# A change to a kernel

A Trainium2 kernel in Tile. Each change is traced through the code before it is run; then its result is given, and at the end why.

## The inputs

From the reference program:

~~~python
D_MODEL = 1024
BATCH = 1
SEQ = 256
DEPTH = 2
CHUNK = 64
EPS = 1e-6
F_MIN = 1e-6
DKA = 128
HA = D_MODEL // DKA
WA = HA * DKA
HB = 8
DKB = D_MODEL // HB
DVB = 2 * DKB
WB_QK = HB * DKB
WB_V = HB * DVB
ROPE_BASE = 10000.0
RET_GN_EPS = 1e-5
NC = 64
HC = D_MODEL // NC
WC = HC * NC
W_LORA = 64
A_LORA = 64
RWKV_GN_EPS = 64e-5
C_SHIFT = 3 * WC + 2 * W_LORA + 2 * A_LORA
IN_SIZES = (WA, WA, WA, WA, WA,
            WB_QK, WB_QK, WB_V, WB_V,
            C_SHIFT, WC,
            3 * D_MODEL)
IN_OFFSETS = tuple(int(v) for v in np.cumsum(IN_SIZES)[:-1])
N_IN = int(sum(IN_SIZES))
kernel_name = "hybrid_hgrn2_retention_rwkv7_bidir"
_first_inputs = setup_inputs
_narrow_inputs = setup_inputs
~~~

The reference program's inputs, by name, type and shape:

~~~text
x: float32 [1, 256, 1024]
norm_g: float32 [2, 1024]
w_in: float32 [2, 1024, 18688]
hgrn_lb_logits: float32 [2, 2, 1024]
hgrn_norm_g: float32 [2, 8, 128]
ret_norm_g: float32 [2, 8, 256]
ret_norm_b: float32 [2, 8, 256]
rwkv_mu: float32 [2, 2, 3328]
rwkv_w0: float32 [2, 2, 1024]
rwkv_w_lora_b: float32 [2, 2, 64, 1024]
rwkv_a0: float32 [2, 2, 1024]
rwkv_a_lora_b: float32 [2, 2, 64, 1024]
rwkv_k_k: float32 [2, 1024]
rwkv_k_a: float32 [2, 1024]
rwkv_r_k: float32 [2, 1024]
rwkv_ln_g: float32 [2, 16, 64]
rwkv_ln_b: float32 [2, 16, 64]
w_branch_a: float32 [2, 1024, 1024]
w_branch_b: float32 [2, 2048, 1024]
w_branch_c: float32 [2, 1024, 1024]
w_out: float32 [2, 1024, 1024]
final_norm_g: float32 [1024]
~~~

## The kernel

This version passes the check below. Parts that the changes do not touch are left out, as marked.

~~~python
import math
from contextlib import ExitStack
import concourse.bass as bass
import concourse.tile as tile
from concourse import mybir
from concourse._compat import with_exitstack
F32 = mybir.dt.float32
F32R = mybir.dt.float32r
U32 = mybir.dt.uint32
AF = mybir.ActivationFunctionType
ALU = mybir.AluOpType
AX = mybir.AxisListType
L = 2
D = 1024
T = 256
# ... lines 16 to 23 stand in the diff
          ("a0", 16), ("kk", 8), ("ka", 8), ("rk", 8), ("lng", 8), ("lnb", 8))
PO = {}
_o = 0
for _n, _c in _PCOLS:
    PO[_n] = _o
# ... lines 29 to 42 stand in the diff
    for p in range(8):
        r.append((("rk", p), "w_in", 0, [(11264 + 128 * p, 128), (11264 + 1024 + 128 * p, 128)]))
        r.append((("vg", p), "w_in", 0, [(11264 + 2048 + 128 * p, 128), (14592 + 128 * p, 128)]))
    for p in range(4):
        for n, o in (("aff", 1024), ("afb", 2048), ("aq", 0), ("ai", 3072), ("ag", 4096)):
            r.append(((n, p), "w_in", 0, [(o + 256 * p, 256)]))
    for p in range(4):
        r.append((("bq", p), "w_in", 0, [(5120 + 256 * p, 256)]))
        r.append((("bk", p), "w_in", 0, [(6144 + 256 * p, 256)]))
# ... lines 52 to 65 stand in the diff
for _i, _b in enumerate(_blocks()):
# ... lines 67 to 73 stand in the diff
    wp = ctx.enter_context(tc.tile_pool(name="wp", bufs=1))
    ps = ctx.enter_context(tc.tile_pool(name="ps", bufs=1, space=bass.MemoryType.PSUM))
# ... lines 76 to 82 stand in the diff
    ident = cc("ident")
    eo = CO["eps"][0]
    EPS = {v: C[:, eo + i:eo + i + 1] for i, v in enumerate((1e-6, 1e-12, 1e-5, 64e-5))}
    P_ = []
    for l in range(L):
# ... lines 88 to 93 stand in the diff
    for l in range(L):
        d = keep.tile([128, 26 + 8 + 8 + 32], F32, name=f"dp{l}")
# ... lines 96 to 106 left out
    mx = keep.tile([128, 16], F32, name="lbmx")
    sm = keep.tile([128, 16], F32, name="lbsm")
# ... lines 109 to 114 left out
    for l in range(L):
        V.tensor_mul(lb[:, l], lb[:, l], sm)
    V.tensor_add(lb[:, 1], lb[:, 0], lb[:, 1])
    V.tensor_sub(lb[:, 1], lb[:, 1], lb[:, 0])
# ... lines 119 to 156 stand in the diff
    def sigmoid_of_exp(t):
        G.tensor_scalar(t, t, EMAX, None, op0=ALU.min)
        S.activation(t, t, AF.Ln, bias=1.0)
        S.activation(t, t, AF.Exp, scale=-1.0)
    def rsqrt(o, i, eps, scale=1.0):
        S.activation(o, i, AF.Ln, bias=EPS[eps], scale=scale)
        S.activation(o, o, AF.Exp, scale=-0.5)
    def silu_from(pool, src, shape, tag, tmp, bufs=1, tb=1):
        g = pool.tile(shape, F32, tag=tag, bufs=bufs, name=tag)
        s = pool.tile(shape, F32, tag=tmp, bufs=tb, name=tmp)
        S.activation(s, src, AF.Exp, scale=-1.0)
        S.copy(g, src)
        sigmoid_of_exp(s)
        G.tensor_mul(g, g, s)
        return g
    def norm_T(l, xs, pool):
        ss = pool.tile([128, 2], F32, tag="n_ss", bufs=1, name="n_ss")
        rs = pool.tile([128, 2], F32, tag="n_rs", bufs=1, name="n_rs")
        xn = pool.tile([128, 2, D], F32, tag="n_xn", bufs=1, name="n_xn")
        for t in range(2):
            S.activation(xn[:, t], xs[:, t], AF.Square, accum_out=ss[:, t:t + 1])
        rsqrt(rs, ss, 1e-6, scale=1.0 / D)
# ... lines 179 to 185 stand in the diff
                    PE.transpose(o[:, j, t * 128:(t + 1) * 128], xn[:, t, k * 128:(k + 1) * 128], ident)
            for j in range(2):
# ... lines 188 to 192 left out
    pers = {}
    def c_setup(pool):
        def zero(name, shape):
# ... lines 196 to 216 stand in the diff
        S.activation(t, src, AF.Copy, scale=DP[l][:, ft:ft + 1])
        V.scalar_tensor_tensor(t[:, 1:T], src[:, 0:T - 1], P_[l][:, mu + ft:mu + ft + 1], t[:, 1:T],
                               op0=ALU.mult, op1=ALU.add)
        V.scalar_tensor_tensor(t[:, 0:T - 1], src[:, 1:T], P_[l][:, mu + 26 + ft:mu + 27 + ft], t[:, 0:T - 1],
                               op0=ALU.mult, op1=ALU.add)
        return t
# ... lines 223 to 226 left out
        S.activation(cw, cw, AF.Exp, scale=-2.0)
# ... lines 228 to 230 left out
    def c_prep(l, p, codes, pool):
        st = {}
        pr = P_[l]
# ... lines 234 to 321 stand in the diff
        s1 = dr.tile([4, 8, 32, 32], F32, tag="s1", name="s1")
        for hb in range(4):
            b = hb % 2
            for d in range(2):
                nc.sync.dma_start(s1[hb, 4 * d:4 * d + 4].rearrange("u j i -> j u i"),
                                  Z[d][32 * hb:32 * hb + 32, :, 5, 32 * b:32 * b + 32])
# ... lines 328 to 404 stand in the diff
        of = osum.rearrange("p c t -> p (c t)")
        o = ps.tile([128, 2, 256], F32, tag="c", bufs=PB["c"], name="c_gn")
        PE.matmul(o[:, 0], cc("cent"), of, start=True, stop=True)
        sq = pool.tile([128, T], F32, tag="c_tmp", bufs=3, name="c_sq2")
        S.activation(sq, o[:, 0], AF.Square)
        PE.matmul(o[:, 1], cc("bones"), sq, start=True, stop=True)
        rsqrt(sq, o[:, 1], 64e-5, scale=1.0 / 64)
        V.tensor_mul(of, o[:, 0], sq)
# ... lines 413 to 419 stand in the diff
        ex = pool.tile([128, 2, 2, T], F32, tag="s_0", bufs=1, name="a_ex")
        for d, n in enumerate(("aff", "afb")):
            o = proj(l, (n, p))
            S.activation(ex[:, :, d], o, AF.Exp, scale=-1.0)
        kqs = pool.tile([128, 2, 3, T], F32, tag="a_kq", bufs=1, name="a_kq")
        lf = pool.tile([128, 2, 2, T], F32, tag="s_1", bufs=1, name="a_lf")
        G.tensor_scalar(ex, ex, EMAX, None, op0=ALU.min)
        S.activation(lf, ex, AF.Ln, bias=1.0)
        kk = kqs[:, :, 0:3:2]
        S.activation(kk, lf, AF.Exp, scale=-1.0)
# ... lines 430 to 441 left out
        sq = pool.tile([128, 2, T], F32, tag="s_tmp", bufs=1, name="s_tmp")
        S.activation(sq, pq, AF.Exp, scale=-1.0)
# ... lines 444 to 453 left out
    def a_head(l, hd, le, kq, v, g, pool, ydst):
        bb = pool.tile([128, 514], F32, tag="a_bb", bufs=1, name="a_bb")
        V.tensor_tensor_scan(bb[:, 0:256], cc("r128"), le[:, 0], 0.0, ALU.mult, ALU.add)
        V.tensor_tensor_scan(bb[:, 511:255:-1], cc("r128"), rev(le[:, 1]), 0.0, ALU.mult, ALU.subtract)
        b2 = bb[:, 0:512].rearrange("p (d t) -> p d t", d=2)
        br = bb.rearrange("p (d t) -> p d t", d=2)
        pt = pool.tile([128, 4, 128], F32, tag="s_p", bufs=1, name="a_pt")
        def halves(ap, s):
            return ap.rearrange("p d (n h s) -> p d n h s", h=2, s=s)
        def pairs(e, s):
# ... lines 464 to 470 stand in the diff
        V.tensor_scalar(ng, b2[:, 1, 128:129], -1.0, None, op0=ALU.mult)
        S.activation(e[:, 0, 128:256], b2[:, 0, 128:256], AF.Exp)
        S.activation(e[:, 1, 0:128], b2[:, 1, 0:128], AF.Exp, scale=-1.0)
        S.activation(e[:, 0, 0:128], b2[:, 0, 0:128], AF.Exp, scale=-1.0, bias=b2[:, 0, 127:128])
        S.activation(e[:, 1, 128:256], b2[:, 1, 128:256], AF.Exp, bias=ng)
        sl = pairs(e, 128)
        o = ps.tile([128, 2, 128], F32, tag="ab", bufs=PB["ab"], name="a_p")
# ... lines 478 to 481 left out
        for s in (64, 32, 16, 8):
            n = 128 // s
            e = pool.tile([128, 2, T], F32, tag="s_e", bufs=2, name="a_e")
            e5, b5 = halves(e, s), halves(b2, s)
# ... lines 486 to 490 left out
            o = ps.tile([128, 2, 128], F32, tag="ab", bufs=PB["ab"], name="a_p")
# ... lines 492 to 502 left out
        S.activation(e2, e, AF.Exp, scale=-1.0)
# ... lines 504 to 506 left out
        ks = pool.tile([128, T], F32, tag="a_ks", bufs=1, name="a_ks")
        G.tensor_add(ks, kq[:, 0], kq[:, 2])
        for m, a, b in (("mlt", e2[:, 0], e[:, 0]), ("mgt", e[:, 1], e2[:, 1]), ("ident", ks, kq[:, 1])):
            o = ps.tile([128, 2, 128], F32, tag="ab", bufs=PB["ab"], name="a_p")
            for t in range(2):
                r = slice(128 * t, 128 * t + 128)
                PE.matmul(o[:, t], a[:, r], b[:, r], start=True, stop=True)
            V.copy_predicated(diag, mask(m), o)
        o = ps.tile([128, 2, T], F32, tag="ab", bufs=PB["ab"], name="a_o")
        p4 = pt.rearrange("p (j i) k -> p j (i k)", j=2)
# ... lines 517 to 523 stand in the diff
        c = PO["hg"] + hd
# ... lines 525 to 535 stand in the diff
            S.copy(qk[:, i], proj(l, (n, p)))
# ... lines 537 to 542 left out
        for h in range(2):
            hd = 2 * p + h
            o = proj(l, ("bv", hd), tok=True)
            v = pool.tile([128, 2, T], F32, tag="s_v", bufs=1, name="b_v")
# ... lines 547 to 553 stand in the diff
                PE.matmul(o[:, t], qk[:, 1, h, 128 * t:128 * t + 128], qk[:, 0, h], start=True, stop=True)
            pm = pool.tile([128, 2, T], F32, tag="s_p", bufs=1, name="b_pm")
            V.tensor_mul(pm, o, gt)
            o = ps.tile([128, 2, T], F32, tag="ab", bufs=PB["ab"], name="b_o")
# ... lines 558 to 561 left out
            rs = pool.tile([128, 2], F32, tag="b_rs", bufs=2, name="b_rs")
# ... lines 563 to 570 left out
            o = ps.tile([128, 2, T], F32, tag="ab", bufs=PB["ab"], name="b_t")
# ... lines 572 to 575 left out
            for j in range(2):
                c = 2 * hd + j
                V.tensor_scalar(y[:, j], o[:, j], P_[l][:, PO["rg"] + c:PO["rg"] + c + 1],
# ... lines 579 to 620 stand in the diff
            V.tensor_add(xs[:, :, r], xs[:, :, r], o)
        return xs
    def final_norm(xs, pool):
        gb = pool.tile([128, D], F32, name="f_g")
        nc.sync.dma_start(gb, fng.to_broadcast([128, D]))
        ss = pool.tile([128, 2], F32, name="f_ss")
        rs = pool.tile([128, 2], F32, name="f_rs")
# ... lines 628 to 634 left out
    x_src = x.rearrange("(t p) d -> p t d", p=128)
    for l in range(layers):
        with tc.tile_pool(name=f"np{l}", bufs=1) as npool:
# ... lines 638 to 665 stand in the diff
                x_src = xd
            elif layers == L:
                final_norm(xs, pool)
            else:
# ... lines 670 to 676 stand in the diff
    put("ident", np.eye(128))
    bones = (i[:, None] // 64 == i[None, :] // 64).astype(np.float64)
    put("bones", bones)
    put("cent", np.eye(128) - bones / 64)
    put("ones", np.ones((128, 128)))
    r, j = (i % 64)[:, None], np.arange(64)[None, :]
    put("masku", np.concatenate([r <= j, j < r, r <= j, r < j], 1))
    put("istack", r == j)
    t = np.arange(256)
    put("r128", np.broadcast_to(t % 128 != 0, (128, 256)))
    put("r64", np.broadcast_to(np.arange(512) % 64 != 0, (128, 512)))
    inv = 10000.0 ** (-np.arange(0, 128, 2, dtype=np.float32) / np.float32(128))
    ang = (t.astype(np.float32)[:, None] * inv.astype(np.float32)[None, :]).astype(np.float64).T
    put("cos", np.concatenate([np.cos(ang), np.cos(ang)], 0))
    put("sin", np.concatenate([-np.sin(ang), np.sin(ang)], 0))
    jj, ii = i[:, None], i[None, :]
    for s in (32, 16, 8):
        put(f"m{s}", (jj // (2 * s) == ii // (2 * s)) & (jj // s != ii // s))
    put("mlt", (jj // 8 == ii // 8) & (jj < ii))
    put("mgt", (jj // 8 == ii // 8) & (jj > ii))
    for n, v in enumerate((1e-6, 1e-12, 1e-5, 64e-5)):
        c[:, CO["eps"][0] + n] = v
    ln = np.log1p(-np.exp2(-5.0 - np.arange(8, dtype=np.float64)))
# ... lines 700 to 719 stand in the diff
    for l in range(L):
        parts = {
            "norm_g": a["norm_g"][l], "lb": a["hgrn_lb_logits"].reshape(-1), "hg": a["hgrn_norm_g"][l].reshape(-1),
# ... lines 723 to 727 left out
        for n, c in _PCOLS:
            pp[l, :, PO[n]:PO[n] + c] = tiles(parts[n])
    lora = np.zeros((L, 8, 128, 4, 128), np.float32)
# ... lines 731 to 738 stand in the diff
    import concourse.bacc as _bacc
    import concourse.tile as _tile
# ... lines 741 to 744 left out
    for name, v in _pack(inputs).items():
        v = _np.ascontiguousarray(v)
# ... lines 747 to 753 stand in the diff
~~~

## The check

Each version is built for the chip and then run in the instruction-level simulator with its race detector on. The run must end, and the outputs must be finite and agree with the reference within bounds. A version can fail by a data race, a semaphore race, a deadlock, NaN or inf, wrong values, a read of memory that it has not written, or a refusal by the build. The simulator fills memory that was never written with NaN and refuses most reads of bytes that still belong to an earlier tile. Tile gives a tile its slot at its first write; tiles of one tag take their slots in the order in which the code first writes them, while other ready work may be reordered; a deadlock over slots is found when the kernel is built.

## Change 1, to the kernel above

~~~diff
--- before.py
+++ after.py
@@ -16,8 +16,14 @@
 NIN = 18688
 KT = D // 128
 NBLK = 93
-WS = (3, 2)
-PB = {"pj": 2, "c": 3, "s": 2, "ab": 1}
+WS = (512, 512)
+TOK = ("ai", "bv", "wo")
+PB = {"pj": 3, "c": 3, "s": 1, "ab": 1}
+LA, ZB, YB, SB = 2, 4, 3, 2
+FILL = {-1: ("A0",), 0: ("A1",), 1: ("A2",), 2: ("A3",), 3: ("B0",), 4: ("B1",), 5: ("B2",), 6: ("B3",)}
+FILL = {k: [(n[0], int(n[1])) for n in v] for k, v in FILL.items()}
+RW = (3, 3, 3)
+TG, YR = 3, 1
 KAPPA = math.exp(-0.5)
 EMAX = 1.8e19
 _PCOLS = (("norm_g", 8), ("lb", 32), ("hg", 8), ("rg", 16), ("rb", 16), ("mu", 52), ("w0", 16),
@@ -29,14 +35,16 @@
     _o += _c
 NP = _o
 _CCOLS = (("ident", 128), ("bones", 128), ("cent", 128), ("ones", 128), ("masku", 256), ("istack", 64),
-          ("r128", 256), ("r64", 512), ("cos", 256), ("sin", 256),
-          ("m32", 128), ("m16", 128), ("m8", 128), ("mlt", 128), ("mgt", 128), ("eps", 8))
+          ("r128", 256), ("r64", 512), ("eps", 8), ("hot", 4))
 CO = {}
 _o = 0
 for _n, _c in _CCOLS:
     CO[_n] = (_o, _o + _c)
     _o += _c
 NCST = _o
+for _i, _n in enumerate(("m32", "m16", "m8", "mlt", "mgt")):
+    CO[_n] = (NCST + 128 * _i, NCST + 128 * _i + 128)
+CO["cos"], CO["sin"] = (NCST + 640, NCST + 896), (NCST + 896, NCST + 1152)
 BK = {}
 def _blocks():
     r = [("codes", "w_in", 0, [(11264 + 3072, 256)])]
@@ -52,14 +60,13 @@
         for h in (2 * p, 2 * p + 1):
             r.append((("bv", h), "w_in", 0, [(7168 + 256 * h, 256)]))
             r.append((("bg", h), "w_in", 0, [(9216 + 256 * h, 256)]))
-    for b in range(4):
-        c = 256 * b
-        for m in range(3):
+    for m in range(3):
+        for b in range(4):
+            c = 256 * b
             r.append((("mg", m, b), "w_in", 0, [(15616 + 1024 * m + c, 256)]))
-        r.append((("wa", b), "w_branch_a", 0, [(c, 256)]))
-        r.append((("wb0", b), "w_branch_b", 0, [(c, 256)]))
-        r.append((("wb1", b), "w_branch_b", 1024, [(c, 256)]))
-        r.append((("wc", b), "w_branch_c", 0, [(c, 256)]))
+            for n, w, r0 in ((("wa", "w_branch_a", 0),), (("wb0", "w_branch_b", 0), ("wb1", "w_branch_b", 1024)),
+                             (("wc", "w_branch_c", 0),))[m]:
+                r.append(((n, b), w, r0, [(c, 256)]))
     for b in range(4):
         r.append((("wo", b), "w_out", 0, [(256 * b, 256)]))
     return r
@@ -67,7 +74,7 @@
     BK[_b[0]] = _i
 assert len(BK) == NBLK
 @with_exitstack
-def trunk(ctx: ExitStack, tc, x, wb, pp, lora, cst, gtab, winit, fng, out, parts="ABCT", layers=L, dbg=None):
+def trunk(ctx: ExitStack, tc, x, wb, pp, lora, cst, gtab, fng, out, parts="ABCT", layers=L, dbg=None):
     nc = tc.nc
     V, S, G, PE = nc.vector, nc.scalar, nc.gpsimd, nc.tensor
     keep = ctx.enter_context(tc.tile_pool(name="keep", bufs=1))
@@ -76,7 +83,7 @@
     dr = ctx.enter_context(tc.tile_pool(name="dr", bufs=2, space=bass.MemoryType.DRAM))
     S.preload_act_table_set("natural_log_exp_and_others")
     C = keep.tile([128, NCST], F32, name="cst")
-    nc.sync.dma_start(C, cst)
+    nc.sync.dma_start(C, cst[:, 0:NCST])
     def cc(n):
         a, b = CO[n]
         return C[:, a:b]
@@ -88,6 +95,10 @@
         t = keep.tile([128, NP], F32, name=f"pp{l}")
         nc.sync.dma_start(t, pp[l])
         P_.append(t)
+    turn = {}
+    def ring(pool, shape, dt, tag, n, name):
+        i = turn[tag] = (turn.get(tag, -1) + 1) % n
+        return pool.tile(shape, dt, tag=f"{tag}{i}", bufs=1, name=name)
     h_hi = keep.tile([128, KT, T], F32R, name="h_hi")
     h_lo = keep.tile([128, KT, T], F32R, name="h_lo")
     DP = []
@@ -119,38 +130,38 @@
     V.tensor_sub(lb[:, 0], lb[:, 0], lb[:, 0])
     V.tensor_scalar(omlb, lb, -1.0, 1.0, op0=ALU.mult, op1=ALU.add)
     def load_w(l, key):
-        his, los = [], []
+        W = []
         for h in range(2):
-            raw = wp.tile([128, 4, 256], F32, tag="wr", bufs=4, name="wr")
+            raw = ring(wp, [128, 1024], F32, "wr", RW[0], "wr")
             nc.sync.dma_start(raw, wb[2 * (l * NBLK + BK[key]) + h])
-            hi = wp.tile([128, 4, 256], F32R, tag="wh", bufs=3, name="wh")
+            hi = ring(wp, [128, 1024], F32R, "wh", RW[1], "wh")
             S.copy(hi, raw)
-            lo = wp.tile([128, 4, 256], F32R, tag="wl", bufs=3, name="wl")
+            lo = ring(wp, [128, 1024], F32R, "wl", RW[2], "wl")
             n = WS[h]
             V.tensor_sub(lo[:, 0:n], raw[:, 0:n], hi[:, 0:n].bitcast(F32))
-            if n < 4:
-                G.tensor_sub(lo[:, n:4], raw[:, n:4], hi[:, n:4].bitcast(F32))
-            his += [hi[:, k] for k in range(4)]
-            los += [lo[:, k] for k in range(4)]
-        return his, los
+            if n < 1024:
+                G.tensor_sub(lo[:, n:], raw[:, n:], hi[:, n:].bitcast(F32))
+            W.append((hi, lo))
+        return W
     def feat_mm(o, W, f, h, first=True, last=True):
-        (whi, wlo), (hhi, hlo) = W, h
+        whi, wlo = (t.rearrange("p (k c) -> p k c", c=128) for t in W[f])
+        hhi, hlo = h
         n = 0
         for k in range(KT):
             for a, b in ((whi, hhi), (whi, hlo), (wlo, hhi)):
-                PE.matmul(o, a[k][:, f * 128:(f + 1) * 128], b[:, k, :],
-                          start=(first and n == 0), stop=(last and n == 3 * KT - 1))
+                PE.matmul(o, a[:, k], b[:, k, :], start=(first and n == 0), stop=(last and n == 3 * KT - 1))
                 n += 1
     def tok_mm(o, W, t, h):
-        (whi, wlo), (hhi, hlo) = W, h
+        hhi, hlo = h
         n = 0
         for k in range(KT):
+            whi, wlo = (w.rearrange("p (k c) -> p k c", c=256)[:, k % 4] for w in W[k // 4])
             for a, b in ((hhi, whi), (hlo, whi), (hhi, wlo)):
-                PE.matmul(o, a[:, k, t * 128:(t + 1) * 128], b[k], start=(n == 0), stop=(n == 3 * KT - 1))
+                PE.matmul(o, a[:, k, t * 128:(t + 1) * 128], b, start=(n == 0), stop=(n == 3 * KT - 1))
                 n += 1
     def proj(l, key, tok=False):
         W = load_w(l, key)
-        o = ps.tile([128, 2, 256], F32, tag="pj", bufs=PB["pj"], name="pj")
+        o = ring(ps, [128, 2, 256], F32, "pj", PB["pj"], f"p_{key if key == 'codes' else key[0]}")
         for f in range(2):
             (tok_mm if tok else feat_mm)(o[:, f], W, f, (h_hi, h_lo))
         return o
@@ -179,7 +190,7 @@
         for t in range(2):
             V.tensor_scalar(xn[:, t], xs[:, t], rs[:, t:t + 1], None, op0=ALU.mult)
         for k2 in range(KT // 2):
-            o = ps.tile([128, 2, 256], F32, tag="pj", bufs=PB["pj"], name="pj")
+            o = ring(ps, [128, 2, 256], F32, "pj", PB["pj"], "pj")
             for j in range(2):
                 k = 2 * k2 + j
                 for t in range(2):
@@ -196,21 +207,16 @@
             t = pool.tile(shape, F32, name=name)
             G.memset(t, 0.0)
             pers[name] = t
-        for n in ("KI", "abd", "bbd", "kbd", "vtbd"):
+        for n in ("abd", "bbd", "kbd", "vtbd"):
             zero(n, [128, 4, 128])
         for n in ("w32", "a21"):
             zero(n, [128, 8, 128])
-        for i in range(3):
-            zero(f"qp{i}", [128, 2, 128])
+        zero("qp", [128, 4, 2, 128])
+        zero("W", [128, 8, 32])
         for i in range(2):
-            zero(f"st{i}", [128, 128])
-        G.tensor_copy(pers["KI"][:, :, 64:128], cc("istack")[:, None, :].to_broadcast([128, 4, 64]))
-    cnt = {"qp": 0, "st": 0}
+            zero(f"mk{i}", [128, 3, 2, 128])
     def rev(ap):
         return ap[:, ::-1]
-    def zpair(zc, n):
-        return bass.AP(
-            tensor=zc.tensor, offset=zc.offset, ap=[list(zc.ap[0]), [64, n], [384, 2], [1, 64]])
     def shift(l, src, ft, pool, tag, bufs=1):
         t = pool.tile([128, T], F32, tag=tag, bufs=bufs, name=tag)
         mu = PO["mu"]
@@ -234,88 +240,80 @@
         def col(n, i):
             return pr[:, PO[n] + i:PO[n] + i + 1]
         o1 = proj(l, ("rk", p))
-        r = shift(l, o1[:, 0], p, pool, "c_r")
-        k = shift(l, o1[:, 1], 8 + p, pool, "c_k")
+        r = shift(l, o1[:, 0], p, pool, "c_r", 2)
+        k = shift(l, o1[:, 1], 8 + p, pool, "c_k", 2)
         o2 = proj(l, ("vg", p))
-        v = shift(l, o2[:, 0], 16 + p, pool, "c_v")
-        st["g"] = silu_from(pool, o2[:, 1], [128, T], "c_g", "c_tmp", bufs=2, tb=3)
+        v = shift(l, o2[:, 0], 16 + p, pool, "c_v", LA + 1)
+        st["g"] = silu_from(pool, o2[:, 1], [128, T], "c_g", "c_tmp", bufs=LA + 1, tb=3)
         sq = pool.tile([128, T], F32, tag="c_tmp", bufs=3, name="c_sq")
         S.activation(sq, k, AF.Square, scale=col("kk", p))
-        pk = ps.tile([128, 2, 256], F32, tag="c", bufs=PB["c"], name="c_pk")
-        PE.matmul(pk[:, 0], cc("bones"), sq, start=True, stop=True)
-        rsqrt(sq, pk[:, 0], 1e-12)
+        pk = ps.tile([128, 256], F32, tag="c", bufs=PB["c"], name="c_pk")
+        PE.matmul(pk, cc("bones"), sq, start=True, stop=True)
+        rsqrt(sq, pk, 1e-12)
         nkk = pool.tile([128, T], F32, tag="c_nkk", bufs=1, name="c_nkk")
         V.scalar_tensor_tensor(nkk, k, DP[l][:, 26 + p:27 + p], sq, op0=ALU.mult, op1=ALU.mult)
-        lt = pool.tile([128, 4, 128], F32, tag="c_lt", bufs=1, name="c_lt")
+        lt = pool.tile([128, 4, 128], F32, tag="c_uu", bufs=1, name="c_lt")
         nc.sync.dma_start(lt, lora[l, p])
-        xw = pool.tile([128, 4, T], F32, tag="c_xw", bufs=1, name="c_xw")
+        xs = pool.tile([128, 2, 520], F32, tag="c_xw", bufs=1, name="c_xw")
+        xw = [xs[:, i, 0:512].rearrange("p (d t) -> p d t", d=2) for i in range(2)]
         for i in range(2):
             o = ps.tile([128, 2, 256], F32, tag="c", bufs=PB["c"], name="c_lo")
             for d in range(2):
                 PE.matmul(o[:, d], lt[:, 2 * i + d], codes[i], start=True, stop=True)
             for d in range(2):
                 c = 42 + 16 * i + 8 * d + p
-                S.activation(xw[:, 2 * i + d], rev(o[:, d]) if d else o[:, d], AF.Exp, scale=-1.0, bias=DP[l][:, c:c + 1])
-        sigmoid_of_exp(xw)
+                S.activation(xw[i][:, d], rev(o[:, d]) if d else o[:, d], AF.Exp, scale=-1.0, bias=DP[l][:, c:c + 1])
+        sigmoid_of_exp(xs[:, :, 0:512])
         ep = pool.tile([128, 2, T], F32, tag="c_ep", bufs=1, name="c_ep")
-        V.tensor_tensor_scan(ep.rearrange("p d t -> p (d t)"), cc("r64"), xw[:, 0:2].rearrange("p d t -> p (d t)"),
+        V.tensor_tensor_scan(ep.rearrange("p d t -> p (d t)"), cc("r64"), xs[:, 0, 0:512],
                              0.0, ALU.mult, ALU.add)
-        em = pool.tile([128, 8, 65], F32, tag="c_em", bufs=1, name="c_em")
+        em = xs[:, 0].rearrange("p (c t) -> p c t", t=65)
         G.memset(em[:, :, 0:1], 1.0)
         S.activation(em[:, :, 1:65], ep.rearrange("p d (c t) -> p (d c) t", t=64), AF.Exp, scale=-KAPPA)
         S.activation(ep, ep, AF.Exp, scale=KAPPA)
-        a = xw[:, 2:4]
+        a = xw[1]
         uu = pool.tile([128, 2, T], F32, tag="c_uu", bufs=1, name="c_uu")
         V.tensor_scalar(uu, a, col("ka", p), DP[l][:, 34 + p:35 + p], op0=ALU.mult, op1=ALU.add)
-        us = pool.tile([128, T], F32, tag="c_tmp", bufs=3, name="c_us")
+        us = pool.tile([128, T], F32, tag="c_bon", bufs=LA + 1, name="c_us")
         V.tensor_add(us, uu[:, 0], rev(uu[:, 1]))
         rkk = pool.tile([128, T], F32, tag="c_tmp", bufs=3, name="c_rkk")
         V.scalar_tensor_tensor(rkk, r, col("rk", p), k, op0=ALU.mult, op1=ALU.mult)
         G.tensor_mul(us, us, rkk)
-        PE.matmul(pk[:, 1], cc("bones"), us, start=True, stop=True)
-        bon = pool.tile([128, T], F32, tag="c_bon", bufs=1, name="c_bon")
-        V.tensor_mul(bon, pk[:, 1], v)
-        st["bon"] = bon
-        KI, abd, bbd, kbd, vtbd = (pers[n] for n in ("KI", "abd", "bbd", "kbd", "vtbd"))
+        st["us"] = us
+        abd, bbd, kbd = (pers[n] for n in ("abd", "bbd", "kbd"))
         for d in range(2):
             V.tensor_mul(uu[:, d], uu[:, d], rev(k) if d else k)
-        G.tensor_mul(xw[:, 2:4], a, ep)
-        Z, vb = [], []
+        V.tensor_mul(uu, uu, ep)
+        G.tensor_mul(a, a, ep)
+        Z = []
         for d in range(2):
-            z = pool.tile([128, 4, 9, 64], F32, tag="c_Z", bufs=4, name="c_Z")
+            z = pool.tile([128, 4, 9, 64], F32, tag="c_Z", bufs=ZB, name="c_Z")
             Z.append(z)
             def ch(ap):
                 return (rev(ap) if d else ap).rearrange("p (c t) -> p c t", t=64)
             emd = em[:, 4 * d:4 * d + 4]
-            V.tensor_mul(KI[:, :, 0:64], uu[:, d].rearrange("p (c t) -> p c t", t=64),
-                         ep[:, d].rearrange("p (c t) -> p c t", t=64))
+            kd = uu[:, d].rearrange("p (c t) -> p c t", t=64)
             V.tensor_mul(z[:, :, 4], ch(nkk), emd[:, :, 0:64])
             V.tensor_mul(z[:, :, 1], ch(r), emd[:, :, 1:65])
             G.tensor_mul(z[:, :, 7], cc("istack")[:, None, :].to_broadcast([128, 4, 64]),
                          emd[:, :, 64:65].to_broadcast([128, 4, 64]))
-            aed = xw[:, 2 + d].rearrange("p (c t) -> p c t", t=64)
+            aed = a[:, d].rearrange("p (c t) -> p c t", t=64)
             for h in range(2):
                 q = slice(64 * h, 64 * h + 64)
                 V.scalar_tensor_tensor(bbd[q, :, q], ch(nkk)[q], -1.0, aed[q], op0=ALU.mult, op1=ALU.mult)
-                S.copy(kbd[q, :, q], KI[q, :, 0:64])
+                S.copy(kbd[q, :, q], kd[q])
                 S.copy(abd[q, :, q], z[q, :, 4])
-                S.copy(vtbd[q, :, q], ch(v)[q])
-            o = ps.tile([128, 4, 128], F32, tag="c", bufs=PB["c"], name="c_vt")
-            for c in range(4):
-                PE.transpose(o[:, c], vtbd[:, c], ident)
-            t = pool.tile([128, 4, 128], F32, tag="c_vb", bufs=3, name="c_vb")
-            S.copy(t, o)
-            vb.append(t)
             for c in range(4):
                 o = ps.tile([128, 8, 64], F32, tag="c", bufs=PB["c"], name="c_p1")
                 PE.matmul(o[:, 2:5], bbd[:, c], z[:, c, 1:8:3], start=True, stop=True)
-                PE.matmul(o[:, 1:7:5], abd[:, c], KI[:, c].rearrange("p (b k) -> p b k", k=64), start=True, stop=True)
+                PE.matmul(o[:, 1], abd[:, c], kd[:, c], start=True, stop=True)
+                PE.matmul(o[:, 6], abd[:, c], cc("istack"), start=True, stop=True)
                 PE.matmul(o[:, 0:6:5], kbd[:, c], z[:, c, 1:8:6], start=True, stop=True)
                 V.tensor_mul(z[:, c, 0:6].rearrange("p (a b) k -> p a b k", b=3)[:, :, 0:3:2],
                              o[:, 0:4].rearrange("p (a b) k -> p a b k", b=2),
                              cc("masku").rearrange("p (a b k) -> p a b k", a=2, b=2))
                 S.copy(z[:, c, 4:9:2], o[:, 4:7])
-        st["Z"], st["vb"] = Z, vb
+        st["Z"], st["v"] = Z, v
         return st
     def c_solve(l, p, st, pool):
         Z = st["Z"]
@@ -328,77 +326,114 @@
         M = pool.tile([128, 32, 32], F32, tag="c_M", bufs=1, name="c_M")
         for q in range(4):
             nc.sync.dma_start(M[32 * q:32 * q + 32], s1.rearrange("h u j i -> (h u) j i"))
-        G.memset(M.rearrange("p j i -> p (j i)")[:, 0:1024:33], 1.0)
-        W = pool.tile([128, 8, 32], F32, tag="c_W", bufs=1, name="c_W")
-        nc.sync.dma_start(W, winit.rearrange("p (c i) -> p c i", i=32))
-        for i in range(1, 32):
-            n = i // 4 + 1
-            tp = pool.tile([128, 8, 32], F32, tag="c_tp", bufs=2, name="c_tp")
-            V.tensor_mul(tp[:, 0:n, 0:i + 1], W[:, 0:n, 0:i + 1],
-                         M[:, None, 0:i + 1, i].to_broadcast([128, n, i + 1]))
-            V.tensor_reduce(W[:, 0:n, i], tp[:, 0:n, 0:i + 1], axis=AX.X, op=ALU.add)
+        W = pers["W"]
+        m, w = M.rearrange("p j i -> p (j i)"), W.rearrange("p c i -> p (c i)")
+        G.memset(m[:, 0:1024:33], 1.0)
+        def at(t, o, *dims):
+            return bass.AP(tensor=t.tensor, offset=t.offset + o, ap=[list(t.ap[0])] + [list(x) for x in dims])
+        tp = pool.tile([128, 8, 4, 4], F32, tag="c_tq", bufs=1, name="c_tp")
+        t4 = tp[:, :, 0]
+        V.tensor_mul(t4[:, :, 0:2], at(m, 34, (132, 8), (33, 2)), at(m, 1, (132, 8), (33, 2)))
+        x31, x20 = at(m, 35, (132, 8), (1, 1)), at(m, 2, (132, 8), (1, 2))
+        V.tensor_add(x31, x31, t4[:, :, 1:2])
+        V.tensor_mul(t4[:, :, 2:4], at(m, 35, (132, 8), (32, 2)), at(m, 1, (132, 8), (1, 2)))
+        V.tensor_add(t4[:, :, 1:2], t4[:, :, 2:3], t4[:, :, 3:4])
+        V.tensor_add(x20, x20, t4[:, :, 0:2])
+        V.tensor_mul(tp, at(m, 0, (132, 8), (1, 4), (32, 4)), cc("hot")[:, None, None, :].to_broadcast([128, 8, 4, 4]))
+        V.tensor_reduce(at(w, 0, (36, 8), (1, 4)), tp, axis=AX.X, op=ALU.add)
+        for n in range(1, 8):
+            j = 4 * n
+            tp = pool.tile([128, n, 4, j], F32, tag="c_tq", bufs=1, name="c_tq")
+            sm = pool.tile([128, n, 4], F32, tag="c_ts", bufs=1, name="c_ts")
+            V.tensor_mul(tp, W[:, 0:n, None, 0:j].to_broadcast([128, n, 4, j]),
+                         M[:, 0:j, j:j + 4].rearrange("p j i -> p i j")[:, None].to_broadcast([128, n, 4, j]))
+            V.tensor_reduce(sm, tp, axis=AX.X, op=ALU.add)
+            V.tensor_mul(tp[:, :, :, 0:4], sm[:, :, None, :].to_broadcast([128, n, 4, 4]),
+                         M[:, j:j + 4, j:j + 4].rearrange("p j i -> p i j")[:, None].to_broadcast([128, n, 4, 4]))
+            V.tensor_reduce(W[:, 0:n, j:j + 4], tp[:, :, :, 0:4], axis=AX.X, op=ALU.add)
         s2 = dr.tile([32, 8, 4, 32], F32, tag="s2", name="s2")
         for q in range(4):
             nc.sync.dma_start(s2[:, :, q], W[32 * q:32 * q + 32])
         st["s2"] = s2
     def c_scan(l, p, st, pool, ydst):
-        Z, vb, s2 = st["Z"], st["vb"], st["s2"]
+        Z, v, s2 = st["Z"], st["v"], st["s2"]
         s2v = s2.rearrange("(h u) c q i -> h (c q) u i", h=4)
-        w, a = pers["w32"], pers["a21"]
+        w, a, vtbd, qp = pers["w32"], pers["a21"], pers["vtbd"], pers["qp"]
         for hb in range(4):
             nc.sync.dma_start(w[32 * hb:32 * hb + 32, :, 32 * hb:32 * hb + 32], s2v[hb])
         for h in range(2):
             for d in range(2):
                 G.tensor_scalar(a[64 * h:64 * h + 32, 4 * d:4 * d + 4, 64 * h + 32:64 * h + 64],
                                 Z[d][64 * h:64 * h + 32, :, 5, 32:64], 1.0, None, op0=ALU.mult)
-        oc = [ps.tile([128, 4, 128], F32, tag="s", bufs=PB["s"], name="c_oc") for d in range(2)]
+        half = (slice(0, 64), slice(64, 128))
+        vb = []
+        for d in range(2):
+            vd = (rev(v) if d else v).rearrange("p (c t) -> p c t", t=64)
+            for q in half:
+                S.copy(vtbd[q, :, q], vd[q])
+            o = ps.tile([128, 4, 128], F32, tag="c", bufs=PB["c"], name="c_vt")
+            for c in range(4):
+                PE.transpose(o[:, c], vtbd[:, c], ident)
+            t = pool.tile([128, 4, 128], F32, tag="c_vb", bufs=2, name="c_vb")
+            S.copy(t, o)
+            vb.append(t)
+        def bank(n):
+            return ps.tile([128, 4, 128], F32, tag="c", bufs=PB["c"], name=n)
+        def two(ap):
+            return ap.rearrange("p c (b k) -> p c b k", k=64)
+        rh = [Z[d][:, :, 2:9:6] for d in range(2)]
+        y, t, mt = [], [], []
+        for d in range(2):
+            o = bank("c_o1")
+            for c in range(4):
+                PE.matmul(o[:, c], w[:, 4 * d + c], rh[d][:, c], start=True, stop=True)
+            y.append(pool.tile([128, 4, 128], F32, tag="c_y", bufs=YB, name="c_y"))
+            S.copy(y[d], o)
+        for d in range(2):
+            o = bank("c_o2")
+            for c in range(4):
+                PE.matmul(o[:, c], a[:, 4 * d + c], y[d][:, c], start=True, stop=True)
+            t.append(pool.tile([128, 4, 128], F32, tag="c_y", bufs=YB, name="c_t"))
+            V.tensor_add(two(t[d]), two(o), rh[d])
+        for d in range(2):
+            z, mk = Z[d], pers[f"mk{d}"]
+            o = bank("c_o3")
+            for c in range(4):
+                PE.matmul(o[:, c], w[:, 4 * d + c], t[d][:, c], start=True, stop=True)
+            for q in half:
+                (V.tensor_copy if q.start else S.copy)(qp[q, :, :, q], two(o[q]))
+            ox, oy = bank("c_ox"), bank("c_oy")
+            for c in range(4):
+                PE.matmul(ox[:, c], qp[:, c, 0], z[:, c, 3:5], start=True, stop=True)
+            for c in range(1, 4):
+                PE.matmul(oy[:, c], qp[:, c, 1], z[:, c, 3:5], start=True, stop=True)
+            for q in half:
+                V.tensor_add(mk[q, :, 0, q], ox[q, 0:3, 64:128], z[q, 0:3, 6])
+                V.tensor_add(mk[q, 1:3, 1, q], oy[q, 1:3, 64:128], z[q, 1:3, 7])
+            m = pool.tile([128, 2, 4, 64], F32, tag="c_y", bufs=YB, name="c_mt")
+            V.tensor_add(m[:, 0], ox[:, :, 0:64], z[:, :, 0])
+            V.tensor_add(m[:, 1, 1:4], oy[:, 1:4, 0:64], z[:, 1:4, 1])
+            mt.append(m)
+        oc = [ps.tile([128, 4, 64], F32, tag="s", bufs=PB["s"], name="c_oc") for d in range(2)]
         sb = [None, None]
         for c in range(4):
             for d in range(2):
-                u = 4 * d + c
-                o = ps.tile([128, 512], F32, tag="c", bufs=PB["c"], name="c_p2")
-                rh = Z[d][:, c, 2:9:6]
-                rb = Z[d][:, c, 3:5]
-                PE.matmul(o[:, 0:128], w[:, u], rh, start=True, stop=True)
-                y = pool.tile([128, 128], F32, tag="c_y", bufs=2, name="c_y")
-                S.copy(y, o[:, 0:128])
-                PE.matmul(o[:, 128:256], a[:, u], y, start=True, stop=True)
-                t = pool.tile([128, 128], F32, tag="c_t", bufs=2, name="c_t")
-                V.tensor_add(t.rearrange("p (b k) -> p b k", k=64), o[:, 128:256].rearrange("p (b k) -> p b k", k=64), rh)
-                PE.matmul(o[:, 0:128], w[:, u], t, start=True, stop=True)
-                qp = pers[f"qp{cnt['qp'] % 3}"]
-                cnt["qp"] += 1
-                for h in range(2):
-                    q = slice(64 * h, 64 * h + 64)
-                    i = o[q, 0:128].rearrange("p (a b) -> p a b", a=2)
-                    if h:
-                        S.copy(qp[q, :, q], i)
-                    else:
-                        V.tensor_copy(qp[q, :, q], i)
-                mm = pool.tile([128, 256], F32, tag="c_mm", bufs=2, name="c_mm")
-                PE.matmul(o[:, 256:384], qp[:, 0], rb, start=True, stop=True)
-                n = 1
+                mk = pers[f"mk{d}"]
+                PE.matmul(oc[d][:, c], vb[d][:, c], mt[d][:, 0, c], start=True, stop=(c == 0))
                 if c:
-                    PE.matmul(o[:, 384:512], qp[:, 1], rb, start=True, stop=True)
-                    n = 2
-                V.tensor_add(mm.rearrange("p (a b k) -> p a b k", a=2, b=2)[:, 0:n],
-                             o[:, 256:512].rearrange("p (a b k) -> p a b k", a=2, b=2)[:, 0:n], zpair(Z[d][:, c], n))
-                PE.matmul(oc[d][:, c], vb[d][:, c], mm[:, 0:128], start=True, stop=(c == 0))
+                    PE.matmul(oc[d][:, c], sb[d], mt[d][:, 1, c], start=False, stop=True)
+                if c == 3:
+                    continue
+                o = ps.tile([128, 128], F32, tag="c", bufs=PB["c"], name="c_st")
+                PE.matmul(o, mk[:, c, 0], vb[d][:, c], start=True, stop=(c == 0))
                 if c:
-                    PE.matmul(oc[d][:, c], sb[d], mm[:, 128:256], start=False, stop=True)
-                if c < 3:
-                    s_ = pers[f"st{cnt['st'] % 2}"]
-                    cnt["st"] += 1
-                    for h in range(2):
-                        q = slice(64 * h, 64 * h + 64)
-                        if h:
-                            S.copy(s_[q, q], oc[d][q, c, 64:128])
-                        else:
-                            V.tensor_copy(s_[q, q], oc[d][q, c, 64:128])
-                    o2 = ps.tile([128, 128], F32, tag="c", bufs=PB["c"], name="c_st")
-                    PE.transpose(o2, s_, ident)
-                    sb[d] = pool.tile([128, 128], F32, tag="c_sb", bufs=2, name="c_sb")
-                    S.copy(sb[d], o2)
+                    PE.matmul(o, mk[:, c, 1], sb[d], start=False, stop=True)
+                sb[d] = pool.tile([128, 128], F32, tag="c_sb", bufs=SB, name="c_sb")
+                (S.copy if d else V.tensor_copy)(sb[d], o)
+        bon = st["us"]
+        o = ps.tile([128, 256], F32, tag="c", bufs=PB["c"], name="c_pb")
+        PE.matmul(o, cc("bones"), bon, start=True, stop=True)
+        V.tensor_mul(bon, o, v)
         osum = pool.tile([128, 4, 64], F32, tag="c_os", bufs=1, name="c_os")
         S.copy(osum, oc[0][:, :, 0:64])
         V.tensor_add(osum, osum, oc[1][:, ::-1, 63::-1])
@@ -413,7 +448,7 @@
         pr = P_[l]
         G.tensor_scalar(of, of, pr[:, PO["lng"] + p:PO["lng"] + p + 1], pr[:, PO["lnb"] + p:PO["lnb"] + p + 1],
                         op0=ALU.mult, op1=ALU.add)
-        G.tensor_add(of, of, st["bon"])
+        G.tensor_add(of, of, bon)
         G.tensor_mul(of, of, st["g"])
         nc.sync.dma_start(ydst[:, p], of)
     def a_pair(l, p, pool, ydst):
@@ -464,7 +499,7 @@
             sl = pool.tile([128, 2, T], F32, tag="a_sl", bufs=2, name="a_sl")
             e5, k5, s5 = halves(e, s), halves(kq, s), halves(sl, s)
             G.tensor_mul(s5[:, :, :, 0], k5[:, 0:2, :, 0], e5[:, :, :, 0])
-            G.tensor_mul(s5[:, ::-1, :, 1], k5[:, 1:3, :, 1], e5[:, :, :, 1])
+            V.tensor_mul(s5[:, ::-1, :, 1], k5[:, 1:3, :, 1], e5[:, :, :, 1])
             return sl
         e = pool.tile([128, 2, T], F32, tag="s_e", bufs=2, name="a_e")
         ng = pool.tile([128, 1], F32, tag="a_ng", bufs=2, name="a_ng")
@@ -517,7 +552,7 @@
         for t in range(2):
             PE.matmul(o[:, 0], v[:, t], p4[:, t], start=(t == 0), stop=(t == 1))
         y = pool.tile([128, T], F32, tag="a_y", bufs=1, name="a_y")
-        rs = pool.tile([128, T], F32, tag="a_rs", bufs=1, name="a_rs")
+        rs = pool.tile([128, T], F32, tag="a_ks", bufs=1, name="a_rs")
         S.activation(rs, o[:, 0], AF.Square)
         PE.matmul(o[:, 1], cc("ones"), rs, start=True, stop=True)
         rsqrt(rs, o[:, 1], 1e-6, scale=1.0 / 128)
@@ -525,11 +560,18 @@
         V.scalar_tensor_tensor(y, o[:, 0], P_[l][:, c:c + 1], rs, op0=ALU.mult, op1=ALU.mult)
         G.tensor_mul(y, y, g)
         nc.sync.dma_start(ydst[:, hd], y)
+    only = {}
+    def for_a(pool):
+        only["A"] = t = pool.tile([128, 640], F32, tag="ab_c", bufs=1, name="a_c")
+        nc.sync.dma_start(t, cst[:, NCST:NCST + 640])
+    def for_b(pool):
+        only["B"] = t = pool.tile([128, 2, T], F32, tag="ab_c", bufs=1, name="b_c")
+        nc.sync.dma_start(t, cst[:, NCST + 640:NCST + 1152].rearrange("p (a t) -> p a t", a=2))
     def mask(n):
-        return cc(n).bitcast(U32)[:, None, :].to_broadcast([128, 2, 128])
+        a, b = CO[n]
+        return (C[:, a:b] if a < NCST else only["A"][:, a - NCST:b - NCST]).bitcast(U32)[:, None, :].to_broadcast([128, 2, 128])
     def b_pair(l, p, pool, ydst):
-        c4 = cc("cos")[:, None, :].to_broadcast([128, 4, T])
-        s4 = cc("sin")[:, None, :].to_broadcast([128, 4, T])
+        c4, s4 = (only["B"][:, i:i + 1].to_broadcast([128, 4, T]) for i in range(2))
         qk = pool.tile([128, 2, 2, T], F32, tag="s_0", bufs=1, name="b_z")
         sw = pool.tile([128, 2, 2, T], F32, tag="s_1", bufs=1, name="b_sw")
         for i, n in enumerate(("bq", "bk")):
@@ -547,7 +589,7 @@
             S.copy(v, o)
             o = proj(l, ("bg", hd))
             g = silu_from(pool, o, [128, 2, T], "s_g", "s_tmp")
-            gt = pool.tile([128, 2, T], F32, tag="s_q", bufs=1, name="b_gt")
+            gt = pool.tile([128, 2, T], F32, tag="a_sl", bufs=2, name="b_gt")
             nc.sync.dma_start(gt, gtab[hd].rearrange("p (j i) -> p j i", j=2))
             o = ps.tile([128, 2, T], F32, tag="ab", bufs=PB["ab"], name="b_s")
             for t in range(2):
@@ -579,42 +621,47 @@
                                 P_[l][:, PO["rb"] + c:PO["rb"] + c + 1], op0=ALU.mult, op1=ALU.add)
             G.tensor_mul(y, y, g)
             nc.sync.dma_start(ydst[:, 2 * hd:2 * hd + 2], y)
-    def load_y(src, pool, n):
-        raw = pool.tile([128, KT, T], F32, tag="yr", bufs=1, name="yr")
-        nc.sync.dma_start(raw, src)
+    def load_y(src, early, pool, n):
         hi = pool.tile([128, KT, T], F32R, name=f"yh{n}")
-        S.copy(hi, raw)
         lo = pool.tile([128, KT, T], F32R, name=f"yl{n}")
-        V.tensor_sub(lo, raw, hi.bitcast(F32))
+        for k in range(0, KT, 4):
+            raw = early.tile([128, 4, T], F32, tag="yr", bufs=YR, name="yr")
+            nc.sync.dma_start(raw, src[:, k:k + 4])
+            S.copy(hi[:, k:k + 4], raw)
+            V.tensor_sub(lo[:, k:k + 4], raw, hi[:, k:k + 4].bitcast(F32))
         return hi, lo
-    def tail(l, ya, yb, yc, x_src, pool):
-        Y = [load_y(ya, pool, 0), load_y(yb[:, 0:8], pool, 1), load_y(yb[:, 8:16], pool, 2), load_y(yc, pool, 3)]
-        xs = pool.tile([128, 2, D], F32, name="t_xs")
-        nc.sync.dma_start(xs, x_src)
-        m_hi = pool.tile([128, KT, T], F32R, name="m_hi")
-        m_lo = pool.tile([128, KT, T], F32R, name="m_lo")
-        for b in range(4):
-            acc = pool.tile([128, 2, T], F32, tag="t_acc", bufs=2, name="t_acc")
-            for m in range(3):
+    def tail(l, ya, yb, yc, x_src, early, pool):
+        acc = [early.tile([128, 2, T], F32, name=f"t_acc{b}") for b in range(4)]
+        Y, xs = [], None
+        for m in range(3):
+            br = ((("wa", 0),), (("wb0", 1), ("wb1", 2)), (("wc", 3),))[m]
+            for b in range(4):
                 o = proj(l, ("mg", m, b))
-                g = pool.tile([128, 2, T], F32, tag="t_g", bufs=2, name="t_g")
+                g = early.tile([128, 2, T], F32, tag="t_g", bufs=TG, name="t_g")
                 S.activation(g, o, AF.Exp, scale=-1.0)
                 sigmoid_of_exp(g)
+                if b == 0:
+                    Y += [load_y(src, early, pool if m else early, n) for src, n in (((ya, 0),), ((yb[:, 0:8], 1), (yb[:, 8:16], 2)), ((yc, 3),))[m]]
                 o = [ps.tile([128, 256], F32, tag="c", bufs=PB["c"], name="t_o") for f in range(2)]
-                br = ((("wa", b), 0),) if m == 0 else ((("wb0", b), 1), (("wb1", b), 2)) if m == 1 else ((("wc", b), 3),)
                 for i, (key, y) in enumerate(br):
-                    W = load_w(l, key)
+                    W = load_w(l, (key, b))
                     for f in range(2):
                         feat_mm(o[f], W, f, Y[y], first=(i == 0), last=(i == len(br) - 1))
                 for f in range(2):
-                    V.tensor_mul((g if m else acc)[:, f], o[f], g[:, f])
+                    V.tensor_mul((g if m else acc[b])[:, f], o[f], g[:, f])
                 if m:
-                    G.tensor_add(acc, acc, g)
-            S.copy(m_hi[:, 2 * b:2 * b + 2], acc)
-            V.tensor_sub(m_lo[:, 2 * b:2 * b + 2], acc, m_hi[:, 2 * b:2 * b + 2].bitcast(F32))
+                    G.tensor_add(acc[b], acc[b], g)
+                if m == 2:
+                    if b == 0:
+                        xs = pool.tile([128, 2, D], F32, name="t_xs")
+                        nc.sync.dma_start(xs, x_src)
+                        m_hi = pool.tile([128, KT, T], F32R, name="m_hi")
+                        m_lo = pool.tile([128, KT, T], F32R, name="m_lo")
+                    S.copy(m_hi[:, 2 * b:2 * b + 2], acc[b])
+                    V.tensor_sub(m_lo[:, 2 * b:2 * b + 2], acc[b], m_hi[:, 2 * b:2 * b + 2].bitcast(F32))
         for b in range(4):
             W = load_w(l, ("wo", b))
-            o = ps.tile([128, 2, 256], F32, tag="pj", bufs=PB["pj"], name="pj")
+            o = ring(ps, [128, 2, 256], F32, "pj", PB["pj"], "pj")
             for t in range(2):
                 tok_mm(o[:, t], W, t, (m_hi, m_lo))
             r = slice(256 * b, 256 * b + 256)
@@ -638,28 +685,34 @@
             xs = npool.tile([128, 2, D], F32, name="xs")
             nc.sync.dma_start(xs, x_src)
             norm_T(l, xs, npool)
-        with tc.tile_pool(name=f"mx{l}", bufs=1) as pool:
+        with tc.tile_pool(name=f"mx{l}", bufs=1) as pool, tc.tile_pool(name=f"ab{l}", bufs=1, side="right") as abp:
             ya, yb, yc = (dbg.get("y" + n) if dbg else dr.tile([128, w, T], F32, tag="y" + n, name="y" + n)
                           for n, w in (("a", 8), ("b", 16), ("c", 8)))
             if "C" in parts:
                 c_setup(pool)
                 codes = c_codes(l, pool)
             st = {}
-            for p in range(-2, 8):
+            for p in range(-LA, 8):
                 if "C" in parts:
                     if p >= 0:
                         c_scan(l, p, st.pop(p), pool, yc)
-                    if p + 2 < 8:
-                        st[p + 2] = c_prep(l, p + 2, codes, pool)
-                        c_solve(l, p + 2, st[p + 2], pool)
-                if "A" in parts and 0 <= p < 4:
-                    a_pair(l, p, pool, ya)
-                if "B" in parts and p >= 4:
-                    b_pair(l, p - 4, pool, yb)
+                    if p + LA < 8:
+                        st[p + LA] = c_prep(l, p + LA, codes, pool)
+                        c_solve(l, p + LA, st[p + LA], pool)
+                for n, i in FILL.get(p, ()):
+                    if n in parts:
+                        if n == "A":
+                            if i == 0:
+                                for_a(abp)
+                            a_pair(l, i, abp, ya)
+                        else:
+                            if i == 0:
+                                for_b(abp)
+                            b_pair(l, i, abp, yb)
         if "T" not in parts:
             continue
-        with tc.tile_pool(name=f"tl{l}", bufs=1) as pool:
-            xs = tail(l, ya, yb, yc, x_src, pool)
+        with tc.tile_pool(name=f"te{l}", bufs=1, side="right", reuse_waits="tile") as early, tc.tile_pool(name=f"tl{l}", bufs=1, reuse_waits="tile") as pool:
+            xs = tail(l, ya, yb, yc, x_src, early, pool)
             if l + 1 < layers:
                 xd = dr.tile([128, 2, D], F32, tag="xd", name="xd")
                 nc.sync.dma_start(xd, xs)
@@ -670,7 +723,7 @@
                 nc.sync.dma_start(out.rearrange("(t p) d -> p t d", p=128), xs)
 def _consts():
     import numpy as np
-    c = np.zeros((128, NCST), np.float32)
+    c = np.zeros((128, NCST + 1152), np.float32)
     def put(n, a):
         c[:, CO[n][0]:CO[n][1]] = a
     i = np.arange(128)
@@ -700,20 +753,20 @@
     dist = np.abs(np.arange(256)[:, None] - t[None, :])
     g = np.exp(dist[None] * ln[:, None, None]) * 128.0 ** -0.5
     g = g.reshape(8, 2, 128, 256).transpose(0, 2, 1, 3).reshape(8, 128, 512).astype(np.float32)
-    ci = np.arange(256)[None, :]
-    winit = ((ci % 32) == 4 * (ci // 32) + (i // 32)[:, None]).astype(np.float32)
-    return c, np.ascontiguousarray(g), winit
+    put("hot", (i // 32)[:, None] == np.arange(4)[None, :])
+    return c, np.ascontiguousarray(g)
 def _pack(inputs):
     import numpy as np
     a = {k: np.asarray(v) for k, v in inputs.items()}
-    wb = np.empty((L * NBLK, 2, 128, 4, 256), np.float32)
+    wb = np.empty((L * NBLK, 2, 128, 1024), np.float32)
     for l in range(L):
         for n, (key, mat, r0, cols) in enumerate(_blocks()):
-            o = 0
-            for c0, w in cols:
-                m = a[mat][l, r0:r0 + 1024, c0:c0 + w].reshape(2, 4, 128, w)
-                wb[l * NBLK + n, :, :, :, o:o + w] = m.transpose(0, 2, 1, 3)
-                o += w
+            m = np.concatenate([a[mat][l, r0:r0 + 1024, c0:c0 + w] for c0, w in cols], 1)
+            if key[0] in TOK:
+                m = m.reshape(2, 4, 128, 256).transpose(0, 2, 1, 3)
+            else:
+                m = m.reshape(8, 128, 2, 128).transpose(2, 1, 0, 3)
+            wb[l * NBLK + n] = m.reshape(2, 128, 1024)
     def tiles(v):
         return v.reshape(-1, 128).T
     pp = np.empty((L, 128, NP), np.float32)
@@ -731,8 +784,8 @@
     for i, n in enumerate(("rwkv_w_lora_b", "rwkv_a_lora_b")):
         for d in range(2):
             lora[:, :, 64 * d:64 * d + 64, 2 * i + d] = a[n][:, d].reshape(L, 64, 8, 128).transpose(0, 2, 1, 3)
-    c, g, wi = _consts()
-    return {"x": a["x"].reshape(T, D), "wb": wb.reshape(-1, 128, 4, 256), "pp": pp, "lora": lora, "cst": c, "gtab": g, "winit": wi,
+    c, g = _consts()
+    return {"x": a["x"].reshape(T, D), "wb": wb.reshape(-1, 128, 1024), "pp": pp, "lora": lora, "cst": c, "gtab": g,
             "fng": a["final_norm_g"].reshape(1, D)}
 def kernel(**inputs):
     import numpy as _np
@@ -747,7 +800,7 @@
         arrays[f"in_{name}_dram"] = v
         args.append(nc.dram_tensor(f"in_{name}_dram", v.shape, _mybir.dt.from_np(v.dtype), kind="ExternalInput").ap())
     args.append(nc.dram_tensor("out_0_dram", (T, D), _mybir.dt.float32, kind="ExternalOutput").ap())
-    with _tile.TileContext(nc) as tc:
+    with _tile.TileContext(nc, schedule_with_timeline_sim=True) as tc:
         trunk(tc, *args)
     r = _run(nc, [arrays], core_ids=[0])
     return r.results[0]["out_0_dram"].reshape(1, T, D)
~~~

### Trace

1. The diff, in order.
   - Constants: `PB` becomes pj 3, c 3, s 1, ab 1; `WS`, `FILL`, `RW`, `SB=3`, `YB=4` arrive.
   - Constants table: masks, cos and sin move behind `NCST`; `hot` is added.
   - `_blocks`: merge blocks are ordered by m.
   - `ring`: one tag per slot, for pj, wr, wh, wl.
   - `load_w`/`feat_mm`/`tok_mm`: weights become `[128,1024]`, per f or per k half.
   - `c_setup`: `KI` and `st` go; `qp`, `W`, `mk` come.
   - `c_prep`: `lt` on tag `c_uu`, `em` laid over `xs[:,0]`, `us` kept on `c_bon`, the v transposes moved out.
   - `c_solve`: 4-column blocks replace the 31-step loop.
   - `c_scan`: batched products, new state recurrence, two `c_oc` on one slot.
   - A/B: `ab_c`, `a_ks` and `a_sl` sharing. Tail: m outer, two pools. Packing and arguments follow.

2. PSUM banks. `pj0..pj2` take 3, `c` 3, `s` 1, `ab` 1: total 8, which the Trainium skill gives as the number of 2 KiB banks. It fits exactly.

3. Weights. Feature packing is `reshape(8,128,2,128).transpose(2,1,0,3)`, so half f holds (k,c), and `feat_mm` reads `W[f]` as `(k c)` with c=128. Token packing has half k//4 holding 4×256; `tok_mm` reads `W[k // 4]` at `k % 4`: k=0 is half 0 entry 0, k=5 half 1 entry 1, k=7 entry 3. `TOK` names ai, bv, wo; bv and wo are seen as token users, while the `ai` call is left out. `lo` is written 0:512 by V and 512: by G, all SBUF. Each load keeps 2 of 3 slots. Argument order x, wb, pp, lora, cst, gtab, fng, out matches `_pack`. Closed.

4. `c_prep` overlays. `lt` is read by the lora matmuls, whose results feed `a`, and `uu` is first written from `a`, so one slot of `c_uu` turns over without a cycle. `em` is 8×65=520 wide; the memset writes column 0 and the activation columns 1:65. `xs[:,0,0:512]` was read by the scan before, and Tile orders that reuse. `xs[:,1,512:520]` is never read.
   `V.tensor_mul(uu, uu, ep)` gives the old KI values; `o[:,1]` and `o[:,6]` get them and `abd` times istack, as the former 1:7:5 did. Closed.

5. `c_solve`, 4×4 block. Flat offsets are 1=(0,1), 2=(0,2), 3=(0,3), 34=(1,2), 35=(1,3), 67=(2,3). The first product gives n12·n01 and n23·n12. `x31` becomes n13+n12·n23. The second gives x13·n01 and n23·n02; their sum goes into slot 1 after its old value was read. `x20` adds n01·n12 to (0,2) and the sum to (0,3), which is the inverse of I−N. Largest offset is 35+924+32=991 <1024.
   Entries below the diagonal are zero by the r<j mask on z5; the diagonal is set by memset.
   `hot[p,j]` picks row q=p//32, and the write at 36c+i is `W[c,4c+i]`.

6. `c_solve`, later blocks. n=1: j=4, columns 0:4 times `M[0:4,4:8]`, then times the inverted block at 4:8. n=4: j=16. n=7: j=28, writing columns 28:32 of c=0..6. Columns below 4c read the zero from `zero("W")` and no line writes them. `hot` is inside the loaded `NCST`. Values agree with the old recurrence.

7. `c_scan` values. z blocks 0 and 6 went with qp part 0, and 1 and 7 with part 1 (old `zpair` steps 64 and 384). The new adds use z0, z6, z1, z7 the same way. The old state was the transpose of the block diagonal of `oc[...,64:128]`; the new `mk` transposed times `vb`, plus `mk1` transposed times `sb`, gives it directly, since `vb` and `sb` are block diagonal. Is an unwritten part read? `m[:,1,0]` and `mk[:,0,1]` are, but only for c≥1 are those families used. `oy[:,0]` is unread. The bon product moves here from `us` and `v`, which have 3 slots with at most two preparations ahead.

8. Do two `c_oc` tiles on one slot deadlock? `oc[1]` cannot be written until `S.copy(osum, oc[0]...)` has read `oc[0]`. The oc[0] chain needs only `sb[0]`. Order on `c_sb`: 0c0, 1c0, 0c1, 1c1, 0c2, 1c2, with three slots. 1c0 stays held. 1c1 takes 0c0's slot once oc0 c1 and the c1 state are issued; it then stays held. 0c2 takes 0c1's slot. oc0 c3 reads 0c2, the copy frees `s`, and 1c2 takes 0c2's slot. Then `oc[1]` runs. The `c_st` PSUM tiles need only those copies; `c_pb` and `c_gn` follow. There is no cycle, given that ready work passes a blocked matmul. With `SB` 2 it would have closed into one; 3 opens it.

9. Accumulation in the `oc` bank. By the Trainium skill a first matmul clears written-bits for the bank on the quadrants written. Column c's pair must finish before column c+1 starts. Both are TensorE writes to one tensor's bank, kept in queue order. Closed.
   The other PSUM rotation: `c_o3`, `c_ox`, `c_oy` hold exactly 3 slots, and the next d's `c_o3` waits on reads already possible.
   `c_y`: y0, y1, t0, t1, then mt takes y0 and y1. Closed.

10. A and B. `ks` is last read by the ident matmul, before `rs` is written. `for_a` loads at A0 and `for_b` at B0, both before use; A3 (p=2) precedes B0 (p=3). Printed mask uses go through `mask`.

11. Tail. `acc[b]` is written at m=0 and added at m=1,2; `m_hi` is allocated at m=2, b=0. `Y` index 3 exists by m=2. Two `t_o` fit 3 slots. xs is loaded before the output adds. Pool reuse rests on the Tile option `reuse_waits`, whose working is not printed.

12. SBUF in bytes, in the mixing phase.
    - keep about 25,200 (cst 6,448, pp 1,632, h 16,384, rest small); wp 36,864.
    - mx: zeros 27,648; Z 36,864; other printed tags 47,856.
    - ab, the larger printed tags: ab_c 2,560, s_0 4,096, a_kq 6,144, s_1 4,096, s_tmp 2,048, a_bb 2,056, s_p 2,048, s_e 4,096, a_sl 4,096, a_ks 1,024, s_v 2,048, s_g 2,048, a_y 1,024 = 37,384.
    - Sum about 211,816 against roughly 212,992 usable (the Trainium skill's 224 less 16 KiB).
    The printed tiles fit by about 1.1 KiB. The code tiles made in `c_codes` are left out; two of 1,024 would take it over by about 0.9 KiB. The scratch setting in `kernel` is left out too. This stays an open risk of a build refusal.

13. Weighing. No printed line yields wrong values, an unwritten read or a cycle. The riskiest new access is `oc[1]` on a single slot, closed by `SB = 3`. The space total is the real doubt, and it depends on unseen lines. Forecast: it passes, with a refusal over space the likeliest failure.

Verdict before the run: it passes the check (chance of passing: 59 in 100).

### Result

The version deadlocked.

~~~text
DeadlockException: Deadlock detected!
Tile b_c_5029 (needed by I-5030, InstDMACopy from kernel.py::569) is waiting for a slot of tag 'ab_c' of pool 'ab0' (bufs=1); all of that tag's slots are held by a_c_923.
Tile c_oc_1558 (needed by I-1564, InstMatmult from kernel.py::422) is waiting for a slot of tag 's' of pool 'ps' (bufs=1); all of that tag's slots are held by c_oc_1557.
Tile c_sb_1588 (needed by I-1589, InstTensorCopy from kernel.py::432) is waiting for a slot of tag 'c_sb' (without tag= or offset=, a tile's tag is its name) of pool 'mx0' (bufs=2); all of that tag's slots are held by c_sb_1567, c_sb_1581.
Tile wr_2645 (needed by I-2646, InstDMACopy from kernel.py::136) is waiting for a slot of tag 'wr1' of pool 'wp' (bufs=1); all of that tag's slots are held by wr_2164.
Tile p_aq_2101 (needed by I-2102, InstMatmult from kernel.py::152) is waiting for a slot of tag 'pj0' of pool 'ps' (bufs=1); all of that tag's slots are held by p_vg_1704.
Tile wr_2652 (needed by I-2653, InstDMACopy from kernel.py::136) is waiting for a slot of tag 'wr2' of pool 'wp' (bufs=1); all of that tag's slots are held by wr_2222.
Tile wh_2166 (needed by I-2167, InstTensorCopy from kernel.py::138) is waiting for a slot of tag 'wh1' of pool 'wp' (bufs=1); all of that tag's slots are held by wh_2089.
Tile wr_2716 (needed by I-2717, InstDMACopy from kernel.py::136) is waiting for a slot of tag 'wr0' of pool 'wp' (bufs=1); all of that tag's slots are held by wr_2229.
Tile wh_2224 (needed by I-2225, InstTensorCopy from kernel.py::138) is waiting for a slot of tag 'wh2' of pool 'wp' (bufs=1); all of that tag's slots are held by wh_2096.
Tile wh_2231 (needed by I-2232, InstTensorCopy from kernel.py::138) is waiting for a slot of tag 'wh0' of pool 'wp' (bufs=1); all of that tag's slots are held by wh_2159.
[cut]
~~~

## Trying a fix

Step 8 names this cycle but reads `SB` as 3; the line `LA, ZB, YB, SB = 2, 4, 3, 2` gives 2. `c_sb_1567` and `c_sb_1581` are 1c0 and 1c1, `c_sb_1588` is 0c2. Direction-outer order frees `oc[0]` without more SBUF.

~~~diff
--- before.py
+++ after.py
@@ -417,6 +417,6 @@
         oc = [ps.tile([128, 4, 64], F32, tag="s", bufs=PB["s"], name="c_oc") for d in range(2)]
         sb = [None, None]
-        for c in range(4):
-            for d in range(2):
+        for d in range(2):
+            for c in range(4):
                 mk = pers[f"mk{d}"]
                 PE.matmul(oc[d][:, c], vb[d][:, c], mt[d][:, 0, c], start=True, stop=(c == 0))
~~~

The `c_sb` order becomes 0c0, 0c1, 0c2, 1c0, 1c1, 1c2, so `oc[0]` finishes before any held state of direction 1 can block it. The copy into `osum` frees tag `s`; then `oc[1]` c1 releases 1c0 for 1c2. At most one `c_st` bank waits. Values and space are unchanged, and `YB` 3 still rotates. Left-out lines and a later fault, in the tail's pool reuse, remain the risk. Chance of passing: 82 in 100.

The patched version passed the check.

The passing run confirms that direction-outer order breaks the cycle; the patched version was not run on a chip. The patch cures the fault for the check with `SB` 2 and one `s` slot kept. It gives up the alternation of the two directions' state chains, so `c_sb` now makes even the first state of direction 1 wait for a slot that direction 0 held. By the printed rotation, `SB = 3` would also open the cycle; no run tested it.

## Why change 1 failed

The rule is the check's: a tile takes its slot at first write, in code order within a tag. A slot passes on only after its holder's last reader, so a state read by a blocked accumulator stays held. Before the change `bufs=PB["s"]` was 2, so `oc[1]` did not wait for the copy of the same scan's `oc[0]` into `osum`, and two `c_sb` slots sufficed. With one `s` slot, 1c0 and 1c1 hold both `c_sb` slots until `oc[1]` can be written; 0c2 then has no slot, and column 3 of `oc[0]`, which reads 0c2, cannot be finished to free `s`.

On a chip. The build stops while the instructions are being ordered, so no program exists and nothing reaches a chip.

The trace in hindsight. Step 1 misread the diff: "`SB=3`, `YB=4` arrive". The printed line gives SB 2 and YB 3. Step 8 ran the right argument with the wrong constant, and step 13 rested the pass on "`SB = 3`". Rereading that one line against `c_scan`'s `bufs=SB` would have shown the deadlock.

Step 9's `c_y` rotation also used four slots. With three, t1 takes y0's, the first mt y1's and the second t0's, all releasable, so the conclusion stands. Step 5's "Largest offset" of 991 is too small: the read `at(m, 0, (132, 8), (1, 4), (32, 4))` reaches 924+3+96=1023, still inside the 1024 elements. Step 7 counts `mk[:,0,1]` as unwritten; the line `zero(f"mk{i}", [128, 3, 2, 128])` fills it with zeros, and no matmul reads it.

Step 12's "other printed tags 47,856" contains both wrong values. With YB 3 and SB 2 it is 45,296, 2,560 less, so the printed sum is about 209,256 and the margin about 3.6 KiB, not 1.1; two code tiles of 1,024 would not take that sum over. The refusal over space that step 13 ranked as likeliest did not come: the patched version, with the same tiles, built and passed.

To carry over. When two accumulators that are filled in alternation are cut to one slot, run the first-write order of the state tag they share with its literal slot count. States held for the blocked accumulator must leave a slot for the chain that would free it.
